# A change to a kernel

A Trainium2 kernel in Tile. Each change is traced through the code before it is run; then its result is given, and at the end why.

## The inputs

From the reference program:

~~~python
D_MODEL = 1024
BATCH = 1
SEQ = 512
DEPTH = 2
CHUNK = 64
N_MIXERS = 2
N_LAYERS_A = (DEPTH + 1) // 2
N_LAYERS_B = DEPTH // 2
A_HEADS = 8
A_HEAD_DIM = 64
A_V_DIM = 2 * A_HEAD_DIM
Q_BLOCK = 128
T5_BUCKETS = 32
T5_MAX_DIST = 1024
B_HEADS = 16
B_HEAD_DIM = D_MODEL // B_HEADS
LEFT_CHUNKS = 8
BAND = (LEFT_CHUNKS + 1) * CHUNK
MAX_REL = 256
N_EXPERTS = 16
N_GROUPS = 4
E_PER_GROUP = N_EXPERTS // N_GROUPS
TOPK_GROUPS = 1
TOP_K = 2
D_FF_EXPERT = 512
NORM_EPS = 1e-6
NEG_INF = -1e30
kernel_name = "hybrid_diffattn_chunkattn_grouped_moe"
_drawn_inputs = setup_inputs
def setup_inputs(seed: int = 0) -> dict:
    key = jax.random.key(seed)
    ks = jax.random.split(key, 24)
    D, F, E = D_MODEL, D_FF_EXPERT, N_EXPERTS
    nrm = lambda k, shape, s: jax.random.normal(k, shape, jnp.float32) * s
    gain = lambda k, shape: 1.0 + 0.02 * jax.random.normal(k, shape, jnp.float32)
    return {
        "x": nrm(ks[0], (BATCH, SEQ, D), 1.0),
        "c": nrm(ks[1], (BATCH, D), 1.0),
        "ada_w": nrm(ks[2], (DEPTH, D, 6 * D), 0.5 * D ** -0.5),
        "ada_b": nrm(ks[3], (DEPTH, 6 * D), 0.01),
        "norm_mix_g": gain(ks[4], (DEPTH, D)),
        "norm_ffn_g": gain(ks[5], (DEPTH, D)),
        "t5_bias": nrm(ks[6], (T5_BUCKETS, A_HEADS), 0.2),
        "a_w_qkv": nrm(ks[7], (N_LAYERS_A, D, 3 * D), D ** -0.5),
        "a_q_gain": gain(ks[8], (N_LAYERS_A, A_HEAD_DIM)),
        "a_k_gain": gain(ks[9], (N_LAYERS_A, A_HEAD_DIM)),
        "a_lambda": nrm(ks[10], (N_LAYERS_A, 4, A_HEAD_DIM), 0.1),
        "a_subln_g": gain(ks[11], (N_LAYERS_A, A_V_DIM)),
        "a_w_o": nrm(ks[12], (N_LAYERS_A, D, D), D ** -0.5),
        "b_w_qkv": nrm(ks[13], (N_LAYERS_B, D, 3 * D), D ** -0.5),
        "b_q_gain": gain(ks[14], (N_LAYERS_B, B_HEAD_DIM)),
        "b_k_gain": gain(ks[15], (N_LAYERS_B, B_HEAD_DIM)),
        "b_rel_bias": nrm(ks[16], (N_LAYERS_B, B_HEADS, 2 * MAX_REL + 1), 0.2),
        "b_w_o": nrm(ks[17], (N_LAYERS_B, D, D), D ** -0.5),
        "router_w": nrm(ks[18], (D, E), D ** -0.5),
        "router_bias": nrm(ks[19], (E,), 0.01),
        "moe_w_gate": nrm(ks[20], (DEPTH, E, D, F), D ** -0.5),
        "moe_w_up": nrm(ks[21], (DEPTH, E, D, F), D ** -0.5),
        "moe_w_down": nrm(ks[22], (DEPTH, E, F, D), F ** -0.5),
    }
def setup_inputs(seed=0):
    import zlib
    import numpy as np
    out = dict(_drawn_inputs(seed))
    spreads = {}
    factors = {'norm_mix_g': 4.612,
     'a_q_gain': 7.605,
     'a_k_gain': 5.93,
     'a_subln_g': 3.519,
     'b_q_gain': 8.0,
     'b_k_gain': 8.0,
     'b_rel_bias': 4.97}
    for name, (base, spread) in spreads.items():
        noise = np.random.default_rng([zlib.crc32(name.encode()), seed]).standard_normal(out[name].shape)
        drawn = base * np.exp(spread * noise) if base else spread * noise
        out[name] = __import__('jax').numpy.asarray(drawn.astype(out[name].dtype))
    for name, factor in factors.items():
        out[name] = (out[name] * factor).astype(out[name].dtype)
    return out
~~~

## The kernel

This version passes the check below. Parts that the changes do not touch are left out, as marked.

~~~python
import math
from contextlib import ExitStack
from itertools import islice
import numpy as np
import concourse.bass as bass
import concourse.tile as tile
from concourse import mybir
from concourse._compat import with_exitstack
F32 = mybir.dt.float32
F32R = mybir.dt.float32r
BF = mybir.dt.bfloat16
F16 = mybir.dt.float16
I32 = mybir.dt.int32
AF = mybir.ActivationFunctionType
OP = mybir.AluOpType
AX = mybir.AxisListType
PSUM = bass.MemoryType.PSUM
DRAM = bass.MemoryType.DRAM
D = 1024
S = 512
NT = S // 128
NE = 16
FF = 512
# ... lines 24 to 29 stand in the diff
        self.nc, self.pool, self.tag, self.bufs = nc, pool, tag, bufs
        self.todo, self.ready, self.live = [], [], []
    def add(self, items):
        self.todo.extend(items)
        self.pump()
# ... lines 35 to 40 stand in the diff
                self.nc.sync.dma_start(s.rearrange("p (a b) -> p a b", b=a.shape[-1]), a)
            self.ready.append(t)
            self.live.append([t, False])
    def take(self):
        return self.ready.pop(0)
    def done(self, t):
        for v in self.live:
            if v[0] is t:
                v[1] = True
        while self.live and self.live[0][1]:
            self.live.pop(0)
        self.pump()
def run_streams(streams):
    live = [[g, float(tot), 0.0] for g, tot in streams]
    while live:
        s = min(live, key=lambda v: v[2] / v[1])
# ... lines 57 to 61 left out
def trunk_kernel(
# ... lines 63 to 67 left out
    router_w, router_bias, moe_w_gate, moe_w_up, moe_w_down,
    t5_onehot, out,
):
    nc = tc.nc
    V, A, P, G = nc.vector, nc.scalar, nc.tensor, nc.gpsimd
    ctx.enter_context(tc.manual_schedule())
    const = ctx.enter_context(tc.tile_pool(name="const", bufs=1))
    small = ctx.enter_context(tc.tile_pool(name="small", bufs=3))
    dram = ctx.enter_context(tc.tile_pool(name="dram", bufs=1, space=DRAM))
    ringp = ctx.enter_context(tc.tile_pool(name="ring", bufs=1))
    psum = ctx.enter_context(tc.tile_pool(name="psum", bufs=1, space=PSUM))
    def bank(tag, bufs):
        return psum.tile([128, 512], F32, tag=tag, name=tag, bufs=bufs)
    def bc_row(ap, off, n):
        return bass.AP(tensor=ap.tensor, offset=ap.offset + off, ap=[[0, 128], [1, n]])
    def col(ap, off, p, n=1):
        return bass.AP(tensor=ap.tensor, offset=ap.offset + off, ap=[[n, p], [1, n]])
    def flip(b):
        v = b.rearrange("p (t i) -> p t i", i=128)
        return bass.AP(tensor=v.tensor, offset=v.offset + 127, ap=[list(v.ap[0]), list(v.ap[1]), [-1, 128]])
    bg, fin_bg = [], []
    def bg_step(n=1, q=None):
        for _ in range(n):
# ... lines 91 to 112 left out
        G.tensor_scalar(m, src, scale, eps, op0=OP.mult, op1=OP.add)
        G.tensor_scalar(y.bitcast(I32), m.bitcast(I32), -0.5, float(0x5F3759DF), op0=OP.mult, op1=OP.add)
        for _ in range(3):
# ... lines 116 to 120 left out
    def rsqrt(n, src, scale, eps, later=None, out=None):
# ... lines 122 to 145 left out
    V.tensor_scalar(cth, cth, 1.0, None, op0=OP.add)
    V.reciprocal(cth, cth)
    V.tensor_mul(csil, ccol, cth)
    R_A = 3
    ring = Ring(nc, ringp, "ring", R_A)
# ... lines 151 to 162 left out
    BLOCKS = []
# ... lines 164 to 178 left out
    def mixer_items(l):
        items = []
# ... lines 181 to 186 left out
    ring.add([ada_item0(0, i) for i in range(4)] + [w_item(0, BLOCKS[0])] + [ada_item0(1, i) for i in range(4)]
             + mixer_items(0))
# ... lines 189 to 191 left out
    ssq = const.tile([128, NT, 2], F32)
    def square(t, nb, sq):
        A.activation(sq, xs[:, t, 512 * nb:512 * nb + 512], AF.Square, accum_out=ssq[:, t, nb:nb + 1])
    for t in range(NT):
        for nb in range(2):
            square(t, nb, bank("s", 2))
    jp = const.tile([128, 128], I32)
    G.iota(jp, pattern=[[1, 128]], base=0, channel_multiplier=-1)
    ident = const.tile([128, 128], F32)
    V.tensor_scalar(ident, jp, 0.0, None, op0=OP.is_equal)
    before = const.tile([128, 128], F16)
    V.tensor_scalar(before, jp, 0.0, None, op0=OP.is_gt)
    ones_b = const.tile([128, 128], F16)
    V.memset(ones_b, 1.0)
    ones_f = const.tile([128, 1], F32)
    V.memset(ones_f, 1.0)
    slot1 = const.tile([128, 128], BF)
    G.iota(slot1, pattern=[[1, 128]], base=1, channel_multiplier=0,
           allow_small_or_imprecise_dtypes=True)
    lower = const.tile([128, 4, 4], F32)
    V.memset(lower, 0.0)
    for e in range(1, 4):
        V.memset(lower[:, e, 0:e], 1.0)
    aux = const.tile([128, NT, NE, 5], BF)
    G.iota(aux[:, :, :, 0], pattern=[[128, NT], [0, NE]], base=-int(OOB), channel_multiplier=0,
# ... lines 217 to 222 stand in the diff
    G.dma_start(rb, bc_row(router_bias, 0, NE))
    gmix = const.tile([128, 2, 8], F32)
    gffn = const.tile([128, 2, 8], F32)
    for l in range(2):
        for o, g in ((gmix, norm_mix_g), (gffn, norm_ffn_g)):
            G.dma_start(o[:, l, :].rearrange("p (h j) -> p h j", j=4),
                        bass.AP(tensor=g.tensor, offset=g.offset + l * D, ap=[[4, 128], [512, 2], [1, 4]]))
    qg = const.tile([128, 2, 2], F32)
    for l, (a, b) in enumerate(((a_q_gain, a_k_gain), (b_q_gain, b_k_gain))):
        for h in range(2):
            G.dma_start(qg[64 * h:64 * h + 64, l, 0:1], col(a, 0, 64))
            G.dma_start(qg[64 * h:64 * h + 64, l, 1:2], col(b, 0, 64))
    gain = const.tile([128, 2, 1], F32)
    lambda_init = 0.8 - 0.6 * math.exp(0.0)
    subg = const.tile([128, 128], F32)
    G.dma_start(subg, bc_row(a_subln_g, 0, 128))
    lam2 = const.tile([128, 4], F32)
    nlam = const.tile([128, 1], F32)
    def gains(rws, lamb, lpr):
        V.tensor_copy(rw[:, :, :NE], rws)
        V.scalar_tensor_tensor(gain, qg[:, :, 0:1], 0.125, qg[:, :, 1:2], op0=OP.mult, op1=OP.mult)
        V.tensor_scalar(subg, subg, 1.0 - lambda_init, None, op0=OP.mult)
        V.tensor_mul(lpr[:, 0, :], lamb[:, 0, :], lamb[:, 1, :])
        V.tensor_mul(lpr[:, 1, :], lamb[:, 2, :], lamb[:, 3, :])
        V.tensor_reduce(lam2[:, 0:2], lpr, axis=AX.X, op=OP.add)
# ... lines 248 to 254 left out
    def split_half(raw, k, scale=None, eng=V):
# ... lines 256 to 293 left out
    def ada_first(h, i):
        raw = ring.take()
# ... lines 296 to 315 left out
    def ada_sum(l, g, v, w, last):
        first = 0 not in mod_ps
# ... lines 318 to 355 left out
        at = (((1, 2), (0, 0)), ((2, 2),), ((3, 0),))[g]
# ... lines 357 to 362 left out
    def first_parts(eng=G):
        raw = ring.take()
        parts = [split_half(raw, k, eng=eng) for k in range(2)]
        ring.done(raw)
        return parts
    def mixer(l, on_half, on_x, before_tail, tail_side, first):
        stk, st = ExitStack(), ExitStack()
        attk = stk.enter_context(tc.tile_pool(name="attk", bufs=1))
        att = st.enter_context(tc.tile_pool(name="att", bufs=1))
# ... lines 372 to 376 left out
        htp = hst.enter_context(tc.tile_pool(name="htp", bufs=1, side="right"))
# ... lines 378 to 388 left out
        if l == 0:
# ... lines 390 to 397 left out
            raw = ring.take()
            first = [split_half(raw, 0, eng=V)]
            cols_first(0)
        state = {}
        def load_split(i):
            raws, parts = [], []
            def piece(k):
                if k == 0:
                    raws.append(ring.take())
                raw = raws[0]
# ... lines 408 to 488 left out
                t = att.tile([128, 512], F32, tag="T", name="T", bufs=2 + 2 * l)
# ... lines 490 to 494 left out
        def post_qk(i, q, raw):
# ... lines 496 to 499 left out
            bg.append(lambda: V.tensor_reduce(ss, sq.rearrange("p t (h d) -> p (t h) d", d=64),
                                              axis=AX.X, op=OP.add))
# ... lines 502 to 505 left out
        def main_block(n):
            kind, i, q = BLOCKS[n]
            parts, _ = state["cur"]
# ... lines 509 to 511 left out
            side = []
# ... lines 513 to 515 left out
            if not nxt:
                side = list(tail_side)
# ... lines 518 to 529 left out
            if kind == "qkv":
                raw = (att if i == 2 else htp).tile([128, NT, 256], F32, tag="v" if i == 2 else "big", name="raw",
# ... lines 532 to 579 left out
        def flush_post():
# ... lines 581 to 583 left out
            i, q, raw = state.pop("post")
# ... lines 585 to 606 left out
        def att_stream(q):
# ... lines 608 to 610 left out
            def scores(pr, qt):
# ... lines 612 to 622 left out
                for m in range(2):
                    T = Tt[2 * q + pr, 0 if l == 0 else m]
# ... lines 625 to 682 left out
                on = att.tile([128, 4, 128], F32, tag="on", name="on", bufs=1)
# ... lines 684 to 735 left out
        idx = {b: n for n, b in enumerate(BLOCKS)}
        groups = []
        for q in range(4):
            groups.append([idx["qkv", i, q] for i in range(3)])
        groups.append([idx["wo", 0, q] for q in range(3)])
# ... lines 741 to 743 left out
        for n, ns in enumerate(groups):
# ... lines 745 to 747 left out
            if 1 <= n <= 4:
                streams.append((att_stream(n - 1), att_cost()))
            if n == 3:
                while ada_tot:
                    ada_tot.pop()()
                while pe_bg:
                    pe_bg.pop(0)()
                state["g1"] = att.tile([128, D], F32, tag="g1", name="g1", bufs=1)
                G.dma_start(state["g1"], bc_row(modd, l * 6 * D + 2 * D, D))
            run_streams(streams)
            for _ in main:
                pass
            flush_post()
            if n == 4:
                state["finish_b"](*state.pop("fin"))
            if n == 3:
                hst.close()
# ... lines 765 to 789 stand in the diff
        hs = dram.tile([S, D], F32, name=f"hs{l}")
        xb = dram.tile([S, D], F32, name=f"xb{l}")
        srw = small.tile([128, NE], F32, tag="srw", name="srw", bufs=2)
        rstd = small.tile([128, NT], F32, tag="rstd", name="rstd", bufs=2)
        T = {}
        def before_tail():
            T["ring"] = Ring(nc, mst.enter_context(tc.tile_pool(name="mring", bufs=1, side="right")), "mring", R_M)
            T["ss"] = small.tile([128, NT, 2], F32, tag="ssx", name="ssx")
            ring.add([a for _, a, w in items if w == 0])
            T["ring"].add([a for _, a, w in items if w == 1])
# ... lines 800 to 823 stand in the diff
            T["rwa"] = p.tile([128, 8, 32], F32, name="rwa")
            V.tensor_mul(T["rwa"], rw, mcol[:, l, 3, :, None].to_broadcast([128, 8, 32]))
            m = p.tile([128, NE, 8], F32, name="rwm")
            V.tensor_mul(m.rearrange("p e j -> p j e"), rw[:, :, 0:NE], mcol[:, l, 2, :, None].to_broadcast([128, 8, NE]))
            V.tensor_reduce(srw, m, axis=AX.X, op=OP.add)
            T["lg"] = bank("o", 1)
        def on_half(t, nb, ps):
            A.activation(ps, xs[:, t, 512 * nb:512 * nb + 512], AF.Square, accum_out=T["ss"][:, t, nb:nb + 1])
        def on_cols(t, k):
            if k == 0:
                T["hT"] = T["p"].tile([128, 8, 128], F32, name="hTr", tag="hTr", bufs=1)
            b = bank("tr", 2)
            for j in range(4):
                P.transpose(b[:, 128 * j:128 * j + 128], xs[:, t, 512 * k + j:512 * k + 512:4], ident)
            if t == NT - 1:
                A.activation(T["hT"][:, 4 * k:4 * k + 4, :], b, AF.Copy)
            else:
                V.tensor_copy(T["hT"][:, 4 * k:4 * k + 4, :], b)
        def on_row(t):
            last = t == NT - 1
            for o in rsqrt1(T["ss"][:, t, 0:1], T["ss"][:, t, 1:2], rstd[:, t:t + 1], V if last else G):
                o()
            h = T["p"].tile([128, D], F32, tag="h", name="h", bufs=3)
# ... lines 847 to 861 left out
        def on_x(t, nb):
            if t + nb == 0:
                on_start()
            elif nb:
# ... lines 866 to 868 left out
                T["keep"] = lambda: nc.sync.dma_start(xb[128 * t:128 * t + 128, :], xs[:, t, :])
                if t < NT - 1:
                    T.pop("keep")()
# ... lines 872 to 874 left out
            if t == NT:
                on_router(NT - 1)
                T["lsb"] = T["p"].tile([128, 128], F32, name="lsb")
                A.activation(T["lsb"], T["lg"][:, 0:128], AF.Copy)
                late.pop(0)()
        ast, tail = mixer(l, on_half, on_x, before_tail, 2 * [lambda: split_next(G)], first)
        T["ring2"] = Ring(nc, rst.enter_context(tc.tile_pool(name="mring2", bufs=1, side="right")), "mring2", R_N)
        T["ring2"].add([a for _, a, w in items if w == 2])
        T["p"] = tp.enter_context(tc.tile_pool(name="trans", bufs=1, side="right"))
        for _ in tail:
            pass
        lgb = bank("tr", 2)
        P.transpose(lgb[:, 0:128], T["lsb"], ident)
        sc = small.tile([128, NT, NE], F32, tag="sc", name="sc", bufs=1)
        E4 = [128, NT, NE]
        V.tensor_tensor(sc, lgb[:, 0:128].rearrange("p (t e) -> p t e", e=32)[:, :, :NE],
                        rstd[:, :, None].to_broadcast(E4), op=OP.mult)
        V.tensor_tensor(sc, sc, srw[:, None, :].to_broadcast(E4), op=OP.add)
        A.activation(sc, sc, AF.Exp, scale=-1.0)
# ... lines 894 to 902 stand in the diff
        tmp = sst.enter_context(tc.tile_pool(name="tmp", bufs=1))
        V.tensor_scalar(sc, sc, 1.0, None, op0=OP.add)
        V.reciprocal(sc, sc)
        sel = tmp.tile(E4, F32, name="sel")
        V.tensor_tensor(sel, sc, rb[:, None, :].to_broadcast(E4), op=OP.add)
        s4 = sel.rearrange("p t (g e) -> p (t g) e", e=4)
        def beats(src, n):
            sh = [128, n, 4, 4]
            d = tmp.tile(sh, F32, name=f"d{n}")
            eq = tmp.tile(sh, F32, name=f"eq{n}")
            i0, i1 = src[:, :, None, :].to_broadcast(sh), src[:, :, :, None].to_broadcast(sh)
            rk = rt.tile([128, n, 4], F32, name=f"rk{n}")
            return rk, [
                lambda: V.tensor_tensor(d, i0, i1, op=OP.subtract),
                lambda: V.scalar_tensor_tensor(eq, d, 0.0, lower[:, None, :, :].to_broadcast(sh),
                                               op0=OP.is_equal, op1=OP.mult),
                lambda: V.scalar_tensor_tensor(eq, d, 0.0, eq, op0=OP.is_gt, op1=OP.add),
                lambda: V.tensor_reduce(rk, eq, axis=AX.X, op=OP.add)]
# ... lines 921 to 928 left out
        V.tensor_reduce(gs.rearrange("p t g -> p (t g)"), pr6, axis=AX.X, op=OP.max)
# ... lines 930 to 934 left out
        rk_ops[3]()
        rkg_ops[3]()
        top = tmp.tile([128, 16, 4], F32, name="top")
        V.tensor_scalar(top, rk, 2.0, None, op0=OP.is_lt)
        rg_b = rkg.rearrange("p t g -> p (t g)")[:, :, None].to_broadcast([128, 16, 4])
        Mb = rt.tile(E4, F16, name="Mb")
        V.scalar_tensor_tensor(Mb.rearrange("p t (g e) -> p (t g) e", e=4), rg_b, 0.0, top,
                               op0=OP.is_equal, op1=OP.mult)
        b = bank("tr", 2)
        P.matmul(b[:, 0:64], before, Mb.rearrange("p t e -> p (t e)"), start=True, stop=False)
        for t in range(NT - 1):
            P.matmul(b[:, NE * (t + 1):64].rearrange("p (t e) -> p t e", e=NE), ones_b,
                     Mb[:, t:t + 1, :].to_broadcast([128, NT - 1 - t, NE]), start=False, stop=(t == NT - 2))
# ... lines 948 to 960 stand in the diff
                c = slice(0 if i is not None else 1, 4 if w is not None else 1)
                P.matmul(b[:, c], rows[:, t, :], a[:, t, c], start=(t == 0), stop=(t == NT - 1 and i is None))
                if i is not None:
                    P.matmul(b[:, 0:1], rows[:, t, :], a[:, t, 4:5], start=False, stop=(t == NT - 1))
            if i is not None:
# ... lines 966 to 973 stand in the diff
            G.memset(t, 0.0)
        def gather(e):
            G.indirect_dma_start(out=hgs[e % HG], out_offset=None, in_=hs,
                                 in_offset=bass.IndirectOffsetOnAxis(ap=idx[:, e:e + 1], axis=0),
                                 bounds_check=S - 1, oob_is_err=False)
        def scatter(ix, y):
            G.indirect_dma_start(out=xb, out_offset=bass.IndirectOffsetOnAxis(ap=ix, axis=0), in_=y, in_offset=None,
                                 bounds_check=S - 1, oob_is_err=False, compute_op=OP.add)
        slot_rows(0)
        slots(0, w=False)
        gather(0)
        sst.close()
        mp = mst.enter_context(tc.tile_pool(name="moe", bufs=1))
# ... lines 987 to 1014 stand in the diff
                P.transpose(b[:, 128 * t:128 * t + 128], oneh[-e][:, t, :], ident)
            spread[e] = mp.tile([128, NT, 128], F32R, tag=f"spread{e - PAIR[0]}", name="spread")
            A.activation(spread[e], b, AF.Copy)
        hgT, gps, ups, he, heT = {}, {}, {}, {}, {}
        def turned(src, k):
            b = bank("tr", 2)
            for j in range(4):
                P.transpose(b[:, 128 * j:128 * j + 128], src[:, 512 * k + j:512 * k + 512:4], ident)
            return b
        def t_row(b, i, f):
            A.activation(f, b[:, 128 * (i % 4):128 * (i % 4) + 128], AF.Identity,
                         scale=mcol[:, l, 3, i:i + 1], bias=mcol[:, l, 2, i:i + 1])
        def t_parts(src, step=4):
            hi = mp.tile([128, 8, 128], F32R, tag="hgTh", name="hgTh")
            lo = mp.tile([128, 8, 128], F32R, tag="hgTl", name="hgTl")
            for k in range(2):
                b = turned(src, k)
                f = mp.tile([128, 4, 128], F32, tag="hgTf", name="hgTf")
                for j in range(0, 4, step):
                    r, s = slice(j, j + step), slice(4 * k + j, 4 * k + j + step)
                    for i in range(j, j + step):
                        t_row(b, 4 * k + i, f[:, i, :])
# ... lines 1037 to 1042 stand in the diff
            return d
# ... lines 1044 to 1051 stand in the diff
                    w = slice(512 * j, 512 * j + 512)
                    three(b, lhs[0][:, 2 * k + j, :], lhs[1][:, 2 * k + j, :], wh[:, w], wl[:, w],
                          k == 0 and j == 0, k == 3 and j == 1)
                split_next()
            return b
        def act1(g, pool):
            t = pool.tile([128, FF], F32, tag="th", name="th", bufs=2)
            A.activation(t, g, AF.Tanh, scale=0.5)
            V.scalar_tensor_tensor(t, t, 1.0, g, op0=OP.add, op1=OP.mult)
            return t
        def act2(t, u, pool):
            V.scalar_tensor_tensor(t, t, 0.5, u, op0=OP.mult, op1=OP.mult)
            return t
        def evac_y(w, banks, y):
            for nb in range(2):
                s = slice(512 * nb, 512 * nb + 512)
# ... lines 1068 to 1097 stand in the diff
                            slot_sums(oho, ax4, ixo, wso)
                            G.indirect_dma_start(out=hgo, out_offset=None, in_=hs,
                                                 in_offset=bass.IndirectOffsetOnAxis(ap=ixo, axis=0),
                                                 bounds_check=S - 1, oob_is_err=False)
                            for k in range(2):
                                b = turned(hgo, k)
                                for i in range(4 * k, 4 * k + 4):
                                    t_row(b, i, hTo[:, i, :])
                            gb, ub = bank("mm", 2), bank("s", 2)
                            for i, bb in enumerate((gb, ub)):
                                for j in range(8):
                                    P.matmul(bb, hTo[:, j, :], piece(i, j, 0), start=(j == 0), stop=(j == 7))
                            heo = act2(act1(gb, mp), ub, mp)
                            heTo = t_mid(heo, mp)
                            ob = [bank("o", 1), bank("ada", 1)]
                            for j in range(4):
                                for nb in range(2):
                                    P.matmul(ob[nb], heTo[:, j, :], piece(2, j, nb), start=(j == 0), stop=(j == 3))
                            scatter(ixo, evac_y(wso, ob, yo))
        def load_rows():
            for t in range(NT):
                nc.sync.dma_start(xs[:, t, :], xb[128 * t:128 * t + 128, :])
        TILES = [(t, nb) for nb in range(2) for t in range(NT)]
        ysplit, cb = {}, {}
        def split_y(e, banks):
            y = mp.tile([128, D], F32, tag="y", name="y", bufs=2)
            hi = wsp.tile([128, D], F32R, tag="whi", name="whi")
            lo = wsp.tile([128, D], F32R, tag="wlo", name="wlo")
            for nb in range(2):
                s = slice(512 * nb, 512 * nb + 512)
                V.scalar_tensor_tensor(y[:, s], banks[nb], wsl[:, e:e + 1], g2[:, s], op0=OP.mult, op1=OP.mult)
                A.activation(hi[:, s], y[:, s], AF.Copy)
                V.tensor_sub(lo[:, s], y[:, s], hi[:, s].bitcast(F32))
            ysplit[e] = (hi, lo)
        def combine(e, tiles):
            for c in tiles:
                t, nb = c
                if e == PAIR[0]:
                    n = TILES.index(c) // 2
                    cb[c] = bank(("mm", "s", "tr", "o" if c == TILES[6] else "ada")[n], 2 if n < 3 else 1)
                for k in range(2):
                    P.matmul(cb[c], spread[e][:, t, :], ysplit[e][k][:, 512 * nb:512 * nb + 512],
                             start=(e == PAIR[0] and k == 0), stop=(e == PAIR[1] and k == 1))
# ... lines 1141 to 1147 stand in the diff
            if e in (5, 7):
# ... lines 1149 to 1155 stand in the diff
            gather(e)
# ... lines 1157 to 1196 stand in the diff
                w = slice(512 * nb, 512 * nb + 512)
# ... lines 1198 to 1209 stand in the diff
                split_y(e - 1, yb2)
# ... lines 1211 to 1217 stand in the diff
            combine(PAIR[1], [c])
            t, nb = c
            s = slice(512 * nb, 512 * nb + 512)
            V.tensor_add(xs[:, t, s], xs[:, t, s], cb.pop(c))
            if l == 0:
                square(t, nb, mp.tile([128, 512], F32, tag="th", name="sq", bufs=2))
            else:
                nc.sync.dma_start(out.rearrange("b (t p) d -> p (b t) d", p=128)[:, t, s], xs[:, t, s])
        first = first_parts() if l == 0 else None
        rst.close()
        mst.close()
def _t5_onehot():
    rel = np.arange(RELW) - S
    nb, mx = 16, 8
    n = np.abs(rel)
    nf = np.maximum(n, 1).astype(np.float32)
    large = mx + (np.log(nf / np.float32(mx)) / np.float32(math.log(1024 / mx)) * np.float32(nb - mx)).astype(np.int32)
    b = np.where(rel > 0, nb, 0) + np.where(n < mx, n, np.minimum(large, nb - 1))
    return (np.arange(32)[:, None] == b[None, :]).astype(np.float32)
_INS = ["x", "c", "ada_w", "ada_b", "norm_mix_g", "norm_ffn_g", "t5_bias",
        "a_w_qkv", "a_q_gain", "a_k_gain", "a_lambda", "a_subln_g", "a_w_o",
        "b_w_qkv", "b_q_gain", "b_k_gain", "b_rel_bias", "b_w_o",
        "router_w", "router_bias", "moe_w_gate", "moe_w_up", "moe_w_down"]
_OUTS = [((1, S, D), "float32")]
def kernel(**inputs):
# ... lines 1243 to 1249 left out
    for name in _INS + ["t5_onehot"]:
        a = np.ascontiguousarray(ins[name])
        arrays[f"in_{name}_dram"] = a
        args.append(nc.dram_tensor(f"in_{name}_dram", a.shape, mybir.dt.from_np(a.dtype),
                                   kind="ExternalInput").ap())
    for i, (shape, dtype) in enumerate(_OUTS):
        args.append(nc.dram_tensor(f"out_{i}_dram", shape, mybir.dt.from_np(np.dtype(dtype)),
# ... lines 1257 to 1261 left out
~~~

## The check

Each version is built for the chip and then run in the instruction-level simulator with its race detector on. The run must end, and the outputs must be finite and agree with the reference within bounds. A version can fail by a data race, a semaphore race, a deadlock, NaN or inf, wrong values, a read of memory that it has not written, or a refusal by the build. The simulator fills memory that was never written with NaN and refuses most reads of bytes that still belong to an earlier tile. Tile gives a tile its slot at its first write; tiles of one tag take their slots in the order in which the code first writes them, while other ready work may be reordered; a deadlock over slots is found when the kernel is built. The race detector takes semaphore waits and drains, with what follows from them, as order. Queue order serves between TensorE's matmuls and transposes, except in the row-tile case below; on another engine it does not order a compute instruction's write after an earlier compute instruction's read, whatever the distance. It also counts as data races, when nothing orders them, two engines on one PSUM bank and 32-partition quadrant, reads included; two matmuls from different row tiles of one tiling mode into one bank and quadrant; and two Pool instructions in which different Q7 cores both read or both write the same 16 partitions, the cores being counted from each operand's start partition. A wait on an engine's compute instruction covers its earlier compute instructions. Most reads of SBUF or PSUM bytes last written under another tensor's name are refused, padding included.

## Change 1, to the kernel above

~~~diff
--- before.py
+++ after.py
@@ -24,6 +24,10 @@
 EPS = 1e-6
 NEG = -1e30
 RELW = 640
+NS = 3
+NP = 3
+NL = NE - NS - 2 * NP
+NR = NE - NS
 OOB = 1024.0
 class Ring:
     def __init__(self, nc, pool, tag, bufs):
@@ -35,6 +39,8 @@
     def pump(self):
         while len(self.live) < self.bufs and self.todo:
             ap = self.todo.pop(0)
+            if callable(ap):
+                ap = ap()
             t = self.pool.tile([128, 2048], F32, tag=self.tag, name=self.tag, bufs=self.bufs)
             for i, a in enumerate(ap):
                 s = t[:, 2048 // len(ap) * i:2048 // len(ap) * (i + 1)]
@@ -217,6 +223,11 @@
            allow_small_or_imprecise_dtypes=True)
     G.iota(aux[:, :, :, 4], pattern=[[0, NT], [0, NE]], base=0, channel_multiplier=1,
            allow_small_or_imprecise_dtypes=True)
+    seq = const.tile([128, NE], F32)
+    G.iota(seq, pattern=[[1, NE]], base=0, channel_multiplier=0, allow_small_or_imprecise_dtypes=True)
+    room = const.tile([128, NE], F32)
+    V.memset(room, 128.0)
+    V.memset(room[:, NE - 2 * NP:NE], 64.0)
     rw = const.tile([128, 8, 32], F32)
     V.memset(rw, 0.0)
     rb = const.tile([128, NE], F32)
@@ -765,25 +776,27 @@
                 before_tail()
         st.close()
         return stk, main_stream([idx["wo", 0, 3]])
-    def weights_items(l):
-        def gu(w, e, h):
-            return [bass.AP(tensor=w.tensor, offset=w.offset + (l * NE + e) * D * FF + h * 512 * FF,
-                            ap=[[4 * FF, 128], [FF, 4], [1, FF]])]
-        def dn(e, h):
-            return [bass.AP(tensor=moe_w_down.tensor,
-                            offset=moe_w_down.offset + (l * NE + e) * D * FF + h * 2 * D,
-                            ap=[[4 * D, 128], [D, 2], [1, D]])]
+    UNITS = [(v,) for v in range(NS)] + [(NS + NL + i, NE - 1 - i) for i in range(NP)] + [(NS + i,) for i in range(NL)]
+    NU = len(UNITS)
+    def n_split(u):
+        return 1 if len(UNITS[u]) == 1 and (u + 1 == NU or len(UNITS[u + 1]) == 1) else 0
+    def weights_items(l, expert):
+        def src(w, v):
+            return w[l, v:v + 1] if v < NS else w[l, bass.ds(expert(v), 1)]
+        def gu(w, v, h):
+            return lambda: [src(w, v).rearrange("o (h p j) f -> p (o h) j f", p=128, j=4)[:, h]]
+        def dn(v, h):
+            return lambda: [src(moe_w_down, v).rearrange("o (p h d) f -> p (o h) d f", p=128, h=2)[:, h]]
         it = []
-        for e in range(NE + 1):
-            if e < NE:
-                it += [("gu", gu(w, e, h)) for w in (moe_w_gate, moe_w_up) for h in range(2)]
-            if e:
-                it += [("gu" if e < 17 else "dn", dn(e - 1, 0)), ("dn", dn(e - 1, 1))]
-        slot = []
-        for i in range(len(it)):
-            slot.append((slot[-1] + 1) % (R_A + R_M + R_N + R_3) if slot else 0)
-        return [(k, a, 0 if i < R_A else 1 if i < R_A + R_M else 2 if i < R_A + R_M + R_N else 3) for (k, a), i in zip(it, slot)]
-    R_M, R_N, R_3 = 5, 4, 0
+        for u in range(NU + 1):
+            if u < NU:
+                k = "gu" if len(UNITS[u]) == 1 else "raw"
+                it += [(k, gu(w, v, h)) for w in (moe_w_gate, moe_w_up) for h in range(2) for v in UNITS[u]]
+            if u:
+                it += [("gu" if h < n_split(u - 1) else "dn", dn(v, h)) for h in range(2) for v in UNITS[u - 1]]
+        n = R_A + R_M + R_N
+        return [(k, a, 0 if i % n < R_A else 1 if i % n < R_A + R_M else 2) for i, (k, a) in enumerate(it)]
+    R_M, R_N = 5, 4
     first = None
     for l in range(2):
         tp, mst, rst = (ExitStack() for _ in range(3))
@@ -800,24 +813,36 @@
             if l == 0:
                 ring.add([w_item(1, BLOCKS[0])] + mixer_items(1))
         split_q, down_q, open_ = [], [], []
-        items = weights_items(l)
+        ids, rows_of = {}, {}
+        def expert(v):
+            if v not in rows_of:
+                rows_of[v] = nc.values_load(ids["t"][0:1, v:v + 1], engines=[mybir.EngineType.SP], min_val=0, max_val=NE - 1)
+            return rows_of[v]
+        items = weights_items(l, expert)
         pieces = list(items)
         def ring_of(w):
-            return (ring, T["ring"], T.get("ring2"), T.get("ring3"))[w]
+            return (ring, T["ring"], T.get("ring2"))[w]
+        def pass_on():
+            while pieces and pieces[0][0] == "dn":
+                r = ring_of(pieces.pop(0)[2])
+                down_q.append((r, r.take()))
         def split_next(eng=V):
             if open_:
                 r, raw = open_.pop()
                 split_q.append(split_half(raw, 1, eng=eng))
                 r.done(raw)
                 return
-            while pieces and pieces[0][0] == "dn":
-                r = ring_of(pieces.pop(0)[2])
-                down_q.append((r, r.take()))
-            if pieces:
+            pass_on()
+            if pieces and pieces[0][0] == "gu":
                 r = ring_of(pieces.pop(0)[2])
                 raw = r.take()
                 split_q.append(split_half(raw, 0, eng=eng))
                 open_.append((r, raw))
+        def raw_next():
+            pass_on()
+            k, _, w = pieces.pop(0)
+            assert k == "raw"
+            return ring_of(w), ring_of(w).take()
         late = []
         def on_start():
             p = T["p"]
@@ -894,9 +919,6 @@
         bg_step(len(late), late)
         tp.close()
         ast.close()
-        if R_3:
-            T["ring3"] = Ring(nc, rst.enter_context(tc.tile_pool(name="mring3", bufs=1, side="right")), "mring3", R_3)
-            T["ring3"].add([a for _, a, w in items if w == 3])
         rt = mst.enter_context(tc.tile_pool(name="route", bufs=1))
         g2 = rt.tile([128, D], F32, name="g2")
         sst = ExitStack()
@@ -948,13 +970,18 @@
         posm = rt.tile(E4, F32, name="posm")
         V.scalar_tensor_tensor(posm, b[:, 0:64].rearrange("p (t e) -> p t e", e=NE), 1.0, Mb,
                                op0=OP.add, op1=OP.mult)
-        idx = rt.tile([128, NE], I32, name="idx")
-        wsl = rt.tile([128, NE], F32, name="wsl")
+        idx = rt.tile([128, NU], I32, name="idx")
+        wsl = rt.tile([128, NU], F32, name="wsl")
         oneh = {}
-        def slot_rows(e):
-            o = oneh[e] = rt.tile([128, NT, 128], BF, tag="oneh", name="oneh", bufs=5)
+        def slot_rows(u, dt=BF):
+            if dt == BF:
+                o = oneh[u] = rt.tile([128, NT, 128], BF, tag="oneh", name="oneh", bufs=5)
+            else:
+                o = oneh[-u] = mp.tile([128, NT, 128], F32, tag="oneh32", name="oneh32")
+            n = 128 // len(UNITS[u])
             for t in range(NT):
-                V.tensor_scalar(o[:, t, :], slot1, posm[:, t, e:e + 1], None, op0=OP.is_equal)
+                for h, v in enumerate(UNITS[u]):
+                    V.tensor_scalar(o[:, t, n * h:n * h + n], slot1[:, 0:n], posm[:, t, v:v + 1], None, op0=OP.is_equal)
         def slot_sums(rows, a, i, w):
             b = bank("tr", 2)
             for t in range(NT):
@@ -966,8 +993,22 @@
                 V.tensor_scalar(i, b[:, 0:1], OOB, None, op0=OP.add)
             if w is not None:
                 V.tensor_reduce(w, b[:, 1:4], axis=AX.X, op=OP.add)
-        def slots(e, i=True, w=True):
-            slot_sums(oneh[e], aux[:, :, e, :], idx[:, e:e + 1] if i else None, wsl[:, e:e + 1] if w else None)
+        def slots(u, i=True, w=True):
+            if len(UNITS[u]) == 1:
+                v = UNITS[u][0]
+                slot_sums(oneh[u], aux[:, :, v, :], idx[:, u:u + 1] if i else None, wsl[:, u:u + 1] if w else None)
+                return
+            b = bank("tr", 2)
+            for t in range(NT):
+                P.matmul(b[:, 0:1], oneh[u][:, t, :], aux[:, t, 0, 0:1], start=(t == 0), stop=False)
+                P.matmul(b[:, 0:1], oneh[u][:, t, :], aux[:, t, 0, 4:5], start=False, stop=(t == NT - 1))
+            V.tensor_scalar(idx[:, u:u + 1], b[:, 0:1], OOB, None, op0=OP.add)
+            b = bank("tr", 2)
+            for t in range(NT):
+                for h, v in enumerate(UNITS[u]):
+                    P.matmul(b[64 * h:64 * h + 64, 0:3], oneh[u][:, t, 64 * h:64 * h + 64], aux[:, t, v, 1:4],
+                             start=(t == 0), stop=(t == NT - 1))
+            V.tensor_reduce(wsl[:, u:u + 1], b[:, 0:3], axis=AX.X, op=OP.add)
         HG = 3
         hgs = [rt.tile([128, D], F32, tag="hg", name="hg", bufs=HG) for i in range(HG)]
         for t in hgs:
@@ -987,28 +1028,48 @@
         b2 = bank("tr", 2)
         for t in range(NT):
             P.matmul(b2[:, 0:NE], ones_b, Mb[:, t, :], start=(t == 0), stop=(t == NT - 1))
-        cmax = rt.tile([128, 1], F32, name="cmax")
-        V.tensor_reduce(cmax, b2[:, 0:NE], axis=AX.X, op=OP.max)
+        cnt = rt.tile([128, NE], F32, name="cnt")
+        key = rt.tile([128, NE], F32, name="key")
+        perm = rt.tile([128, NR, NR], F32, name="perm")
+        place = rt.tile([128, NR], F32, name="place")
         flag = rt.tile([1, 1], I32, name="flag")
-        V.tensor_copy(flag, cmax[0:1, :])
+        ids["t"] = rt.tile([1, NE], I32, name="ids")
         gw = rt.tile(E4, F32, name="gw")
         gsum = rt.tile([128, NT], F32, name="gsum")
+        def moved(src, n):
+            s = mp.tile([128, n, NR, NR], F32, tag="y", name="moved", bufs=2)
+            sh = [128, n, NR, NR]
+            V.tensor_tensor(s, src[:, :, None, :].to_broadcast(sh), perm[:, None, :, :].to_broadcast(sh), op=OP.mult)
+            V.tensor_reduce(src, s, axis=AX.X, op=OP.add)
+        def order_experts():
+            V.tensor_copy(cnt, b2[:, 0:NE])
+            V.scalar_tensor_tensor(key, cnt, -float(NE), seq, op0=OP.mult, op1=OP.add)
+            sh = [128, NR, NR]
+            k = key[:, NS:]
+            V.tensor_tensor(perm, k[:, None, :].to_broadcast(sh), k[:, :, None].to_broadcast(sh), op=OP.is_lt)
+            V.tensor_reduce(place, perm, axis=AX.X, op=OP.add)
+            V.tensor_tensor(perm, seq[:, 0:NR, None].to_broadcast(sh), place[:, None, :].to_broadcast(sh), op=OP.is_equal)
+            V.tensor_copy(key, seq)
+            moved(key[:, None, NS:], 1)
+            V.tensor_copy(ids["t"], key[0:1, :])
+            moved(posm[:, :, NS:], NT)
+            moved(gw[:, :, NS:], NT)
+            moved(cnt[:, None, NS:], 1)
+            V.tensor_sub(cnt, cnt, room)
+            V.tensor_reduce(place[:, 0:1], cnt, axis=AX.X, op=OP.max)
+            V.tensor_copy(flag, place[0:1, 0:1])
         def gate_weights():
             V.tensor_mul(gw, sc, Mb)
             V.tensor_reduce(gsum, gw, axis=AX.X, op=OP.add)
             V.reciprocal(gsum, gsum)
             V.tensor_tensor(gw, gw, gsum[:, :, None].to_broadcast(E4), op=OP.mult)
+            order_experts()
             for i in range(1, 4):
                 G.tensor_copy(aux[:, :, :, i], gw)
                 if i < 3:
                     G.tensor_sub(gw, gw, aux[:, :, :, i])
-        gate_weights()
-        PAIR = (NE - 2, NE - 1)
+        PAIR = (NU - 2, NU - 1)
         spread = {}
-        def pair_rows(e):
-            o = oneh[-e] = mp.tile([128, NT, 128], F32, tag="oneh32", name="oneh32")
-            for t in range(NT):
-                V.tensor_scalar(o[:, t, :], slot1, posm[:, t, e:e + 1], None, op0=OP.is_equal)
         def pair_cols(e):
             b = bank("tr", 2)
             for t in range(NT):
@@ -1037,6 +1098,16 @@
                     A.activation(hi[:, s, :], f[:, r, :], AF.Copy)
                     V.tensor_sub(lo[:, s, :], f[:, r, :], hi[:, s, :].bitcast(F32))
             return hi, lo
+        def t_whole(src):
+            f = mp.tile([128, 8, 128], F32, tag="hgTh", name="hgTw")
+            for k in range(2):
+                b = turned(src, k)
+                for j in range(4):
+                    t_row(b, 4 * k + j, f[:, 4 * k + j, :])
+            return f
+        def t_unit(u):
+            src = hgs[u % HG]
+            return t_parts(src) if len(UNITS[u]) == 1 else t_whole(src)
         def t_mid(src, pool):
             d = pool.tile([128, 4, 128], F32, tag="heT", name="heT")
             A.activation(d, turned(src, 0), AF.Copy)
@@ -1044,8 +1115,23 @@
         def three(o, lh, ll, wh, wl, first, last):
             for i, (a, b) in enumerate(((lh, wh), (ll, wh), (lh, wl))):
                 P.matmul(o, a, b, start=(first and i == 0), stop=(last and i == 2))
+        def pair(b, lhs, w, first, last):
+            for h in range(2):
+                s = slice(64 * h, 64 * h + 64)
+                P.matmul(b[s, :], lhs[:, s], w[h], start=first, stop=last)
         def half(lhs, tag):
             b = bank(tag, 2)
+            if not isinstance(lhs, tuple):
+                for k in range(2):
+                    ws = [raw_next() for _ in range(2)]
+                    for j in range(4):
+                        pair(b, lhs[:, 4 * k + j, :], [w[:, 512 * j:512 * j + 512] for _, w in ws],
+                             k == 0 and j == 0, k == 1 and j == 3)
+                    for r, w in ws:
+                        r.done(w)
+                return b
+            while len(split_q) < 2:
+                split_next()
             for k in range(4):
                 wh, wl = split_q.pop(0)
                 for j in range(2):
@@ -1068,30 +1154,35 @@
                 V.scalar_tensor_tensor(y[:, s], banks[nb], w, g2[:, s], op0=OP.mult, op1=OP.mult)
             return y
         def overflow():
-            cv = nc.values_load(flag[0:1, 0:1], min_val=0, max_val=S)
-            with tc.If(cv > 128):
+            cv = nc.values_load(flag[0:1, 0:1], min_val=-128, max_val=S)
+            with tc.If(cv > 0):
                 with tc.tile_pool(name="ovf", bufs=1) as op_:
                     pe4 = op_.tile([128, NT], F32, name="pe4")
+                    rm = op_.tile([128, 1], F32, name="rm")
                     ax4 = op_.tile([128, NT, 5], BF, name="ax4")
                     ps4 = op_.tile([128, NT], F32, name="ps4")
                     ixo = op_.tile([128, 1], I32, name="ixo")
                     wso = op_.tile([128, 1], F32, name="wso")
                     oho = mp.tile([128, NT, 128], BF, tag="heTh", name="oho")
                     hgo = mp.tile([128, D], F32, tag="y", name="hgo", bufs=2)
-                    yo = mp.tile([128, D], F32, tag="hgTl", name="yo")
+                    yo = mp.tile([128, D], F32, tag="y", name="yo", bufs=2)
                     hTo = yo.rearrange("p (j i) -> p j i", i=128)
                     wbuf = [mp.tile([128, 512], F32, tag=f"spread{i}", name="wbuf") for i in range(2)]
                     G.memset(hgo, 0.0)
                     with tc.For_i(0, NE, 1) as ev:
                         V.tensor_copy(pe4, posm[:, :, bass.ds(ev, 1)])
+                        V.tensor_copy(rm, room[:, bass.ds(ev, 1)])
+                        V.tensor_scalar(pe4, pe4, rm, None, op0=OP.subtract)
                         V.tensor_copy(ax4, aux[:, :, bass.ds(ev, 1), :])
-                        wsrc = [w[l, bass.ds(ev, 1)].rearrange("o (h p j) f -> p (o h) j f", p=128, j=4)
+                        xv = nc.values_load(ids["t"][0:1, bass.ds(ev, 1)], engines=[mybir.EngineType.SP],
+                                            min_val=0, max_val=NE - 1)
+                        wsrc = [w[l, bass.ds(xv, 1)].rearrange("o (h p j) f -> p (o h) j f", p=128, j=4)
                                 for w in (moe_w_gate, moe_w_up, moe_w_down)]
                         def piece(i, j, nb):
                             w = wbuf[(j + nb) % 2]
                             nc.sync.dma_start(w, wsrc[i][:, j // 4, j % 4, 512 * nb:512 * nb + 512])
                             return w
-                        for s in range(1, NT):
+                        for s in range(NT):
                             V.tensor_scalar(ps4, pe4, -128.0 * s, None, op0=OP.add)
                             for t in range(NT):
                                 V.tensor_scalar(oho[:, t, :], slot1, ps4[:, t:t + 1], None, op0=OP.is_equal)
@@ -1141,7 +1232,7 @@
         def next_slots(e):
             if e + HG < PAIR[0]:
                 slots(e + HG)
-            if e + HG < NE:
+            if e + HG < NU:
                 gather(e + HG)
             if e in (4, 6):
                 slots(PAIR[e // 2 - 2])
@@ -1149,7 +1240,6 @@
                 pair_cols(PAIR[e // 2 - 2])
         T.pop("keep")()
         G.dma_start(g2, bc_row(modd, l * 6 * D + 5 * D, D))
-        overflow()
         for e in range(1, HG):
             slot_rows(e)
             slots(e, w=False)
@@ -1157,40 +1247,45 @@
         split_next()
         split_next()
         hgT[0] = t_parts(hgs[0], 2)
-        for e in range(NE + 1):
+        gate_weights()
+        for e in range(NU + 1):
+            if e == NS + 1:
+                overflow()
             if e + HG < PAIR[0]:
                 slot_rows(e + HG)
             if e in (4, 6):
                 slot_rows(PAIR[e // 2 - 2])
             if e in (5, 7):
-                pair_rows(PAIR[e // 2 - 2])
-            if e < NE:
+                slot_rows(PAIR[e // 2 - 2], F32)
+            if e < NU:
                 g = half(hgT[e], "mm")
                 th = act1(g, mp)
             if e:
                 f = t_mid(he.pop(e - 1), mp)
                 heT[e - 1] = [f]
-                if e < 17:
+                if n_split(e - 1):
                     hi = mp.tile([128, 2, 128], F32R, tag="heTh", name="heTh")
                     lo = mp.tile([128, 2, 128], F32R, tag="heTl", name="heTl")
                     A.activation(hi, f[:, 0:2, :], AF.Copy)
                     V.tensor_sub(lo, f[:, 0:2, :], hi.bitcast(F32))
                     heT[e - 1] += [hi, lo]
-            if e < NE:
+            if e < NU:
                 u = half(hgT[e], "s")
                 he[e] = act2(th, u, mp)
-            if e + 1 < NE:
-                hgT[e + 1] = t_parts(hgs[(e + 1) % HG])
+            if e + 1 < NU:
+                hgT[e + 1] = t_unit(e + 1)
             if 0 < e <= HG:
                 slots(e - 1, i=False)
             if not e:
                 next_slots(e)
                 continue
-            if e == NE:
+            if e == NU:
                 combine(PAIR[0], TILES[:6])
+            pass_on()
+            two = len(UNITS[e - 1]) == 2
             hT_ = heT.pop(e - 1)
-            raws = [down_q.pop(0) for _ in range(1 if e < 17 else 2)]
-            parts = [] if e >= 17 else [split_q.pop(0) for _ in range(2)]
+            raws = [down_q.pop(0) for _ in range(4 if two else 2 - n_split(e - 1))]
+            parts = [split_q.pop(0) for _ in range(2 * n_split(e - 1))]
             yb2 = []
             for nb in range(2):
                 b = bank("o" if nb == 0 else "ada", 1)
@@ -1198,12 +1293,15 @@
                 for j, (wh, wl) in enumerate(parts):
                     three(b, hT_[1][:, j, :], hT_[2][:, j, :], wh[:, w], wl[:, w], j == 0, False)
                 for j in range(len(parts), 4):
-                    wd = raws[j // 2 - len(raws)][1][:, D * (j % 2):D * (j % 2) + D]
-                    P.matmul(b, hT_[0][:, j, :], wd[:, w], start=(j == 0), stop=(j == 3))
+                    c = slice(D * (j % 2) + 512 * nb, D * (j % 2) + 512 * nb + 512)
+                    if two:
+                        pair(b, hT_[0][:, j, :], [v[:, c] for _, v in raws[2 * (j // 2):2 * (j // 2) + 2]], j == 0, j == 3)
+                    else:
+                        P.matmul(b, hT_[0][:, j, :], raws[j // 2 - len(raws)][1][:, c], start=(j == 0), stop=(j == 3))
                 yb2.append(b)
             for r, wd in raws:
                 r.done(wd)
-            for _ in parts:
+            while len(split_q) < 4 and (open_ or pieces and pieces[0][0] != "raw"):
                 split_next()
             next_slots(e)
             if e - 1 in PAIR:
@@ -1211,7 +1309,7 @@
             else:
                 y = mp.tile([128, D], F32, tag="y", name="y", bufs=2)
                 scatter(idx[:, e - 1:e], evac_y(wsl[:, e - 1:e], yb2, y))
-            if e == NE - 2:
+            if e == NU - 2:
                 load_rows()
         combine(PAIR[0], TILES[6:])
         for c in TILES:
~~~

### Trace

1. The hunks, in order.
- Constants: NS=3, NP=3, NL=16-3-6=7, NR=13.
- `Ring.pump`: an item may be a callable.
- Const tiles `seq` and `room` (128, and 64 in columns 10..15).
- `UNITS`, `n_split` and `weights_items`, with a register-held expert index; `R_3` is removed.
- `expert`, `pass_on`, `raw_next`; the `ring3` branch is removed.
- `slot_rows`/`slots` by unit; `idx` and `wsl` become [128,NU].
- `cnt`, `key`, `perm`, `place`, `ids`; `order_experts` and `moved` (tag "y").
- `t_whole` (tag "hgTh"), `t_unit`, `pair`, `half` with a raw path.
- `overflow`: `rm`, `yo` moved to tag "y", range(NT), expert from `ids`, now called at e==4.
- Main loop over NU=13, down-projection with pairs, refill loop.

2. Units: (0),(1),(2),(10,15),(11,14),(12,13),(3)..(9). NU=13 and PAIR=(11,12). `n_split` gives 1,1,0,0,0,0 and then 1 for units 6..12.

3. Item list: u0 items 0-3; u1 4-7 with dn 8 ("gu"), 9; u2 10-13 with 14 ("gu"), 15; u3 raw 16-23 with dn 24,25; u4 raw 26-33, dn 34-37; u5 raw 38-45, dn 46-49; u6 gu 50-53, dn 54-57; u7 gu 58-61. The ring period is 12. Is `ids["t"]` read before it is written? The first item with v>=3 is 16, which replaces item 4. Item 4 is split in unit 0's up half, after `gate_weights()` has run `V.tensor_copy(ids["t"], key[0:1, :])`. The initially loaded items 0..11 and the refills 12..15 have v<3. Closed.

4. Do the takes ever meet an empty `ready`?
- e=0: `split_q` starts with items 0 and 1 (four halves) and ends with 4 and 5.
- e=1: the up half adds 8, passes 9, adds 10. `parts` takes 8 and the refill adds 11.
- e=2: 12 and 13, then 14; item 15 passes and the head is "raw". `parts` takes 14, leaving 0.
- e=3: raw 16-23. Item 21 needs 9 done (e=1), and 23 needs 11 done (e=2). Then `raws` is 24,25, which need 12 and 13.
- e=4: 26 needs 14 and 27 needs 15; `raws` 34-37, with 36 needing 24, done at e=3.
- e=5: raw 38-45, dn 46-49, and the refill splits 50,51, which need 38,39.
- e=6: 52,53, then `pass_on` takes 54-57, and 58,59 need 46,47, done at e=5.
- e=12: `pass_on` empties `pieces`, and `open_ or pieces and ...` ends the loop. e=13 finds one dn and two halves.
All counts meet.

5. Ordering arithmetic. `key = seq - 16*cnt`; `perm[j,i] = k[i] < k[j]`, whose sum is j's rank with counts descending, and keys are distinct. Then `perm[r,j] = (r == place[j])`, and `moved` forms the sum over j of src[j]*perm[r,j]. `moved` needs 4*169*4=2704 bytes within the 4096 of tag "y". `gw` is formed with the unpermuted `Mb` before `order_experts()`, then permuted, and only then copied to `aux`. `slots(0..2, w=False)` reads only columns 0 and 4 of `aux`, and columns 0..2 of `posm` are never moved. Correct.

6. Pair matmuls: `b[s, :]` with s = 0:64 and 64:128. Each clears the bank over its own two quadrants, as the Trainium skill's PSUM page gives the zero region, so neither `start=first` spoils the other. The output start partitions 0 and 64 are legal column tiles, and different column tiles may share a bank on disjoint partitions. The stationary rows span all 128 partitions, so there are no distinct row tiles. Closed.

7. Weight layouts: dn "o (p h d) f" has rows 4p+2h+d, matching `[4D,128],[D,2]` plus h*2*D; with j=2h+d it matches `raws[2*(j//2):...]` and `D*(j%2)`. Merging (o h) has o of size 1; how the builder merges it is not printed, so nothing is rested on it.

8. Overflow at e=4. `hgT[4]` lives in "hgTh", which overflow does not use. `he[3]` holds one of two "th" slots across the block, and the body calls `act1` four times. Is that a slot deadlock? With slots taken from a free pool, each `heo` is released after `t_mid` and the other slot serves again. `heTh` was last used for unit 1; "spread" is first written at e=5. Both "y" slots are free once unit 2's scatter is done. `posm - room` is 1-based past the room, and unrouted tokens are negative. At most 448 rows fit four passes. Closes, under that allocation.

9. `load_rows()` at e==11 follows the scatter of unit 10, the last before PAIR. `spread` tiles for 11 and 12 are made at e=5 and 7. Gathers reach unit 12 at e=9. `hgs` is zeroed and stale rows carry weight 0. Consistent.

10. Scatter of a pair unit: `scatter(idx[:, e - 1:e], ...)` with `compute_op=OP.add`. In the earlier kernel a column of `idx` held one expert's tokens, each at most once. Now rows 0..63 hold expert a's tokens and rows 64..127 expert b's. Can one token stand in both halves? `TOPK_GROUPS = 1` and `TOP_K = 2`: each token chooses two experts of the same group of four. The pair is picked by count rank, (10,15),(11,14),(12,13), and nothing in `order_experts` keeps group mates apart. Where a pair lies in one group, each token that chose both appears twice among the 128 indices of one DMA.

11. What does such a DMA do? The Trainium skill's DMA page says indices must be unique within one DMA: with accumulate-add a repeated row keeps the initial value plus exactly one addend. The repeated token would lose one expert's whole contribution. No later line restores it: pairs are units 3..5, outside `PAIR`, so they do not use the `combine` matmul path that would sum both.

12. How likely is a shared group? For random experts, a given pair shares one with probability about 3/15. There are three pairs in each of two layers, and a lightly loaded group tends to put several experts at the low ranks together. At least one such pair is more likely than not. With about 128 tokens a group and six pairs of experts in it, some twenty tokens would then be affected, each losing a gate-weighted expert output. The repeated gathers are harmless, since a source may repeat. How the simulator adds repeated rows is not printed, so a sequential add would hide the fault.

13. Weighing. Ring order, slots, PSUM regions and the permutation close. The merge in step 7 and the slot choice in step 8 remain small build risks. The substantive fault is the repeated destination index in one accumulating scatter (steps 10 to 12), which depends on the drawn counts and yields finite wrong rows. The forecast is wrong values, with real doubt because both the pair's membership and the simulator's add are unseen.

Verdict before the run: it gives wrong values (chance of passing: 50 in 100).

### Result

The version deadlocked.

~~~text
DeadlockException: Deadlock detected!
Tile th_5064 (needed by I-4951, BassTileConditionalBlock from kernel.py::1158) is waiting for a slot of tag 'th' (without tag= or offset=, a tile's tag is its name) of pool 'moe' (bufs=2); only 1 of that tag's slots is held (by th_4842), but this control-flow block can't start until as many are free as its body uses.
If the tiles on a line above must be live at the same time, raise bufs= for their tag or give some of them another tag.
  line 1356, in kernel: with _tile.TileContext(nc) as tc:
~~~

## Trying a fix

The message says the conditional block opened in `overflow` needs slots of tag 'th' in pool 'moe' (bufs=2), and one is held. `he[3] = act2(th, u, mp)` is made at e == 3 and read by `t_mid(he.pop(e - 1), mp)` only at e == 4. The change put `overflow()` at `if e == NS + 1:`, between the two. Its body calls `act1(gb, mp)` four times and so uses both slots; the block needs both free before it starts, while the reader of the held one comes after it. Step 8 assumed slots were taken one by one inside the block. The body needs a temporary that nothing holds. "hgTf" is free: `t_parts` last used it for unit 2 at e == 1, and it has the same 2048 bytes, so no space is added.

~~~diff
--- before.py
+++ after.py
@@ -1141,6 +1141,6 @@
                 split_next()
             return b
-        def act1(g, pool):
-            t = pool.tile([128, FF], F32, tag="th", name="th", bufs=2)
+        def act1(g, pool, tag="th", bufs=2):
+            t = pool.tile([128, FF], F32, tag=tag, name="th", bufs=bufs)
             A.activation(t, g, AF.Tanh, scale=0.5)
             V.scalar_tensor_tensor(t, t, 1.0, g, op0=OP.add, op1=OP.mult)
@@ -1199,5 +1199,5 @@
                                 for j in range(8):
                                     P.matmul(bb, hTo[:, j, :], piece(i, j, 0), start=(j == 0), stop=(j == 7))
-                            heo = act2(act1(gb, mp), ub, mp)
+                            heo = act2(act1(gb, mp, "hgTf", 1), ub, mp)
                             heTo = t_mid(heo, mp)
                             ob = [bank("o", 1), bank("ada", 1)]
~~~

The block no longer asks for 'th', so `he[3]` may stay live across it. Its other tags in pool 'moe', "y", "heTh", "heT", "spread0", "spread1" and now "hgTf", have no printed tile that is both written before the block and read after it. The four passes reuse one "hgTf" slot in turn, as they do "heT". Left are the repeated destination rows of a pair's scatter from steps 10 to 12, and the registers held on SP; both may show once the build ends. Chance of passing: 62 in 100.

The patched version stopped with an error in the simulator.

~~~text
ValueError: indirect scatter repeats destination indices within one instruction (index: positions) {42: [5, 66], 52: [7, 67], 77: [10, 70], 80: [11, 71]} … with compute_op=add: trn2 combines the initial value with ONE of those positions' data, not all of them; destination indices must be unique within an indirect DMA
~~~

### A second try, on top of the first

The first fault is gone: the version builds, and the simulator now meets another that the deadlock hid, the one of steps 10 and 11. Index 42 stands at positions 5 and 66, 52 at 7 and 67: one position below 64 and one from 64 up in each, the two halves of a pair unit. `scatter(idx[:, e - 1:e], ...)`, now reached with pairs from `UNITS`, sends both experts' tokens in one accumulating DMA. Each half alone holds one expert's tokens, each once. So the repair issues two scatters, with the other half's indices at OOB, which `bounds_check` drops. Three more columns of `idx` hold the upper halves; 13 columns take 52 bytes and 16 take 64, the same when padded to 32. The gather may keep its repeats, and `overflow` scatters one expert at a time.

~~~diff
--- before.py
+++ after.py
@@ -971,5 +971,5 @@
         V.scalar_tensor_tensor(posm, b[:, 0:64].rearrange("p (t e) -> p t e", e=NE), 1.0, Mb,
                                op0=OP.add, op1=OP.mult)
-        idx = rt.tile([128, NU], I32, name="idx")
+        idx = rt.tile([128, NU + NP], I32, name="idx")
         wsl = rt.tile([128, NU], F32, name="wsl")
         oneh = {}
@@ -1309,5 +1309,13 @@
             else:
                 y = mp.tile([128, D], F32, tag="y", name="y", bufs=2)
-                scatter(idx[:, e - 1:e], evac_y(wsl[:, e - 1:e], yb2, y))
+                evac_y(wsl[:, e - 1:e], yb2, y)
+                if two:
+                    up = NU + e - 1 - NS
+                    V.tensor_scalar(idx[0:64, up:up + 1], ones_f[0:64, :], OOB, None, op0=OP.mult)
+                    V.tensor_copy(idx[64:128, up:up + 1], idx[64:128, e - 1:e])
+                    V.tensor_scalar(idx[64:128, e - 1:e], ones_f[64:128, :], OOB, None, op0=OP.mult)
+                scatter(idx[:, e - 1:e], y)
+                if two:
+                    scatter(idx[:, up:up + 1], y)
             if e == NU - 2:
                 load_rows()
~~~

Each DMA now names every in-range row at most once, and Tile orders the two scatters through `xb`, as it must already order those of successive units, which share tokens. The lower half's column is overwritten only after its gather and after the copy of its upper half. The slots and padded space stay as they were. What remains is the unproved part of the change: the pair matmuls, the permuted experts and the overflow block, none yet compared with the reference. Chance of passing: 76 in 100.

The patched version passed the check.

The last run confirms both patches together. The first alone got past the build and then stopped at the scatter; the second was not run alone, and the patched version was not run on a chip. They cure both faults. Every pair unit keeps its place and its halves, but its one accumulating DMA becomes two, of which the second waits for the first, as it must where both add to one row of `xb`. Another place to mend is `order_experts`, which could keep group mates out of one pair; no run tried that.

## Why change 1 failed

The rule is the message's own: a control-flow block cannot start until as many slots of a tag that its body allocates are free as its body uses, so the tiles of that tag still to be read after the block must leave that many free. Before the change `overflow()` ran ahead of `for e in range(NE + 1)`, with no "th" tile live.

The second rule is that of the Trainium skill's DMA page, which the simulator enforces by refusing the instruction: the destination indices of one indirect DMA must be unique. The patched version passed with many rows at `OOB` in one scatter, so indices that `bounds_check` drops may repeat. Earlier each column of `idx` held one expert's tokens, and that kept them so.

On a chip. The build stops while the instructions are being ordered, so no program exists and nothing reaches a chip.

The trace in hindsight. Step 8 went wrong. It asked the right question, saw `he[3]` live, and closed with "each `heo` is released after `t_mid` and the other slot serves again". That assumed that the block may start on one free slot and recycle it, as straight-line code would, without checking how a conditional block claims slots. Step 13 then left this as a "small build risk".

Steps 10 and 11 found the second fault, and the first try's run bore them out: with the deadlock gone, a scatter that repeated rows across its two halves was met. Step 12 left open how the simulator adds repeated rows. It does not add them in sequence or return wrong values; it stops with an error, so the forecast of wrong values named the line of the second fault but the wrong outcome, and missed the deadlock that came first.

The counts in steps 2 to 5 and 9 hold on recount, except for one date in step 4: it has item 11 done at e=2, but the refill at e=1 splits both halves of item 11, and `split_next` calls `r.done(raw)` there. Item 23 is therefore loaded earlier than the step says, and its conclusion stands.

To carry over. When a conditional block moves into a pipelined loop, list each tag its body allocates and each tile of that tag still to be read after the block; by this message the block needs its slots free before it starts. When two experts come to share one indirect scatter, accumulating or not, ask whether one token can have chosen both.
